# A change to a kernel

A Trainium2 kernel in raw Bass. Each change is traced through the code before it is run; then its result is given, and at the end why.

## The inputs

From the reference program:

~~~python
D_MODEL = 2048
BATCH = 1
SEQ = 256
DEPTH = 2
MIX_WIDTH = 2048
CONV_WIDTH = 1024
CONV_KERNEL = 31
MOBA_HEADS = 8
MOBA_HEAD_DIM = 128
MOBA_WIDTH = MOBA_HEADS * MOBA_HEAD_DIM
MOBA_BLOCK = 256
MOBA_TOPK = 3
MOBA_QCHUNK = 32
EVEN_IN = 3 * CONV_WIDTH + 4 * MOBA_WIDTH
DSA_HEADS = 16
DSA_HEAD_DIM = 128
DSA_WIDTH = DSA_HEADS * DSA_HEAD_DIM
Q_LORA = 512
KV_LORA = 256
IDX_HEADS = 16
IDX_DIM = 64
DSA_TOPK_MAX = 256
DSA_QCHUNK = 128
ODD_IN = Q_LORA + KV_LORA + IDX_DIM + IDX_HEADS + DSA_WIDTH
N_EVEN = (DEPTH + 1) // 2
N_ODD = DEPTH // 2
EPS = 1e-6
DEPTH_2 = 1
N_DN_HEADS = 8
DN_HEAD_DIM = 128
DN_WIDTH = N_DN_HEADS * DN_HEAD_DIM
N_FOURIER_GROUPS = 8
FOURIER_GROUP_DIM = 128
FOURIER_WIDTH = N_FOURIER_GROUPS * FOURIER_GROUP_DIM
CONV_WIDTH_2 = 5
CHUNK = 64
D_FF = 4 * D_MODEL
N_BRANCHES = 2
SPLIT_SIZES = (DN_WIDTH, DN_WIDTH, DN_WIDTH, DN_WIDTH, FOURIER_WIDTH, 4 * N_DN_HEADS, N_BRANCHES * D_MODEL)
IN_WIDTH = int(sum(SPLIT_SIZES))
def setup_inputs(seed=0):
    out = dict(first_inputs(seed))
    for name, value in second_inputs(seed + 1).items():
        if name != "x":
            out[name + "_2"] = value
    return out
def setup_inputs(seed=0):
    import zlib
    import numpy as np
    out = dict(_drawn_inputs(seed))
    spreads = {}
    factors = {'even_norm': 7.755,
     'even_b_glu': 8.0,
     'even_b_dw': 6.25,
     'even_conv_ln_g': 8.0,
     'even_conv_ln_b': 8.0,
     'even_b_pw': 7.255,
     'odd_norm': 4.294,
     'odd_q_norm': 5.846,
     'odd_kv_norm': 8.0,
     'odd_ik_ln_g': 5.805,
     'odd_ik_ln_b': 6.809,
     'g_mix_2': 4.341,
     'g_dn_head_2': 22.498,
     'g_mlp_2': 12.021,
     'g_final_2': 8.425}
    for name, (base, spread) in spreads.items():
        noise = np.random.default_rng([zlib.crc32(name.encode()), seed]).standard_normal(out[name].shape)
        drawn = base * np.exp(spread * noise) if base else spread * noise
        out[name] = jnp.asarray(drawn.astype(out[name].dtype))
    for name, factor in factors.items():
        out[name] = (out[name] * factor).astype(out[name].dtype)
    return out
~~~

## The kernel

This version passes the check below. Parts that the changes do not touch are left out, as marked.

~~~python
from contextlib import ExitStack
import numpy as np
import concourse.bass as bass
from concourse import mybir
F32 = mybir.dt.float32
F32R = mybir.dt.float32r
BF16 = mybir.dt.bfloat16
ALU = mybir.AluOpType
ACT = mybir.ActivationFunctionType
AX = mybir.AxisListType
P = 128
T = 256
TT = T // P
D = 2048
DC = D // P
EPS = 1e-6
CW = 1024
TAPS = 31
HE, DH = 8, 128
HO = 16
QL, KVL = 512, 256
IH, ID = 16, 64
TOPK = 64
HN = 8
NT = 5
FG = 8
DFF = 8192
LEVELS = 7
UK, UN = 4, 256
SLOTS = 4
GROUP = 2
ROWS = {}
def _rows():
    at = 0
    for name, n in (("even_norm", 16), ("odd_norm", 16), ("g_mix_2", 16), ("g_mlp_2", 16), ("g_final_2", 16),
                    ("even_b_glu", 16), ("even_b_dw", 8), ("even_conv_ln_g", 8), ("even_conv_ln_b", 8),
                    ("even_b_pw", 8), ("even_w_dw", 248), ("odd_q_norm", 4), ("odd_kv_norm", 2), ("g_dn_head_2", 1),
                    ("conv_w_2", 120), ("ik_g", 1), ("ik_b", 1), ("final_norm", 16)):
        ROWS[name] = at
        at += n
    return at
N_ROWS = _rows()
N_PACKS = -(-N_ROWS // P)
ZB = 56
Z_AVAL, Z_AGT, Z_AGATE, Z_Q, Z_K, Z_V, Z_BGATE = (8 * n for n in range(7))
Z_OGATE, Z_QLAT, Z_CQ, Z_CKV, Z_IQ = 0, 16, 48, 52, 16
Z_DQ, Z_DK, Z_DV, Z_DZ, Z_F, Z_DN, Z_DFT = 0, 8, 16, 24, 32, 40, 40
LINEARS = (("even_w_in", 112), ("even_w_pw", 8), ("even_w_out", 32), ("odd_w_in", 20), ("odd_w_iq", 4), ("odd_gate", 24),
           ("odd_w_qb", 8), ("odd_w_uk", 4), ("odd_w_uv", 4), ("odd_w_out", 32), ("w_in_2", 80),
           ("gates", 64), ("mix", 32), ("w_o_2", 32), ("mlp", 256))
UNIT0 = {}
_at = 0
for _name, _n in LINEARS:
    UNIT0[_name] = _at
    _at += _n
UNITS = _at
GROUPS = (("even_w_in", 28), ("even_w_pw", 4), ("even_w_out", 8), ("odd_w_in", 5), ("odd_w_iq", 4), ("odd_gate", 6),
          ("odd_w_qb", 8), ("odd_w_uk", 16), ("odd_w_uv", 8), ("odd_w_out", 8), ("w_in_2", 20),
          ("gates", 16), ("mix", 16), ("w_o_2", 8), ("mlp", 160))
GROUP0 = {}
_at = 0
for _name, _n in GROUPS:
    GROUP0[_name] = _at
    _at += _n
class Steps:
    def __init__(self, sem, names, first=0):
        self.sem = sem
        self.first = first
        self.names = list(names)
        self.n = len(self.names)
        self.index = {name: i for i, name in enumerate(self.names)}
        assert len(self.index) == self.n
    def at(self, name, r=0):
        return r * self.n + (self.index[name] + 1 + self.first)
    def done(self, r):
        return r * self.n + self.first
def four1(v):
    return v.rearrange("p (n i) -> p n i", n=4)
def flat(v):
    return v.rearrange("p d c h -> p (d c h)")
NORMS = ("even_norm", "odd_norm", "final_norm", "g_mix_2", "g_mlp_2", "g_final_2")
SPLIT_ROUND = (0, 1, None, 2, 3, 4)
XB = (0, 8, 16, 24, 32, 64)
KUS = {"even_w_in": 4, "even_w_pw": 2, "even_w_out": 4, "odd_w_in": 4, "odd_gate": 4, "odd_w_iq": 1, "odd_w_qb": 1,
       "odd_w_out": 4, "w_in_2": 4, "w_o_2": 4, "mlp": 4}
A_FREE = (0, UNIT0["even_w_out"], None, UNIT0["odd_w_out"], UNIT0["mlp"])
def build(nc, t, out):
    ctx = ExitStack()
    with ctx:
        def sb(name, shape, dt=F32):
            return ctx.enter_context(nc.sbuf_tensor(name, shape, dt))
        def sem(name):
            return ctx.enter_context(nc.semaphore(name))
        opened = []
        def steps(name, names):
            return Steps(sem(name), names)
        def rounds(name, names):
            opened.append(Steps(sem(name), names, first=1))
            return opened[-1]
        raw = sb("raw", [P, SLOTS, UK * UN])
        w_hi = sb("w_hi", [P, SLOTS, UK * UN], F32R)
        w_lo = sb("w_lo", [P, SLOTS, UK * UN], F32R)
# ... lines 103 to 106 left out
        scr = sb("scr", [P, 4, 512])
# ... lines 108 to 125 left out
        lin_ps = ctx.enter_context(nc.psum_tensor("lin_ps", [P, 4, 512], F32))
        ps = ctx.enter_context(nc.psum_tensor("ps", [P, 4, 512], F32))
        raw_in = [sem(f"raw_in{s}") for s in range(SLOTS)]
        hi_done = sem("hi_done")
        lo_done = sem("lo_done")
        unit_used = sem("unit_used")
        part_done = sem("part_done")
        group_free = sem("group_free")
# ... lines 134 to 167 left out
        qb_dve = steps("qb_dve", ["hi", "lo"])
        da_act = [steps(f"da_act{w}", ["stage", "p0", "p1", "ohi"]) for w in range(2)]
        da_pe = [rounds(f"da_pe{w}", ["s", "pt", "o"]) for w in range(2)]
        da_dve = [rounds(f"da_dve{w}", ["mask", "max", "neg", "rsum", "n0", "n1", "ptc", "olo"]) for w in range(2)]
        uv_dve = steps("uv_dve", ["gate", "hi", "lo"])
        sc_pe = steps("sc_pe", ["scal", "cum"])
        sc_act = steps("sc_act", ["b0", "b1", "e", "ln", "ea", "eg", "er"])
        sc_dve = steps("sc_dve", ["a0", "a1", "neg", "abs", "pos", "sp", "nea", "g0", "g1", "gc", "rem", "ne"])
        fo_act = steps("fo_act", ["stage", "ab", "hi"])
        fo_pe = rounds("fo_pe", ["ab", "o"])
        fo_dve = rounds("fo_dve", ["lo"])
        dn_dve = [rounds(f"dn_dve{w}", [f"cv{y}{k}" for k in range(NT) for y in range(3)]
                         + ["rn", "qn", "kn", "gb", "dsub", "dmin", "mt1", "mt2", "qk", "t0", "u0", "mm0"]
                         + [y for l in range(LEVELS - 1) for y in (f"mm{l + 1}", f"t{l + 1}", f"u{l + 1}")]
                         + [f"u{LEVELS}", "vn1a", "vn1b", "vka", "vkb", "r2a", "r2b", "vn2a", "vn2b", "o", "orn",
                            "on0", "on1", "ot", "hi", "lo"]) for w in range(2)]
        dn_act = [rounds(f"dn_act{w}", ["sl0", "sl1", "sl2", "sq", "root", "tok", "dexp"] + [f"x{l}" for l in range(LEVELS)]
                         + ["s", "qs0", "qs1", "os0", "os1", "oroot", "sz"]) for w in range(2)]
        dn_pe = [steps(f"dn_pe{w}", ["l2", "tok", "gc", "gram"] + [y for l in range(LEVELS) for y in (f"x{l}", f"tu{l}")]
                       + ["y1", "s", "ks", "qs", "y2", "o", "ot"]) for w in range(2)]
        mx_act = steps("mx_act", ["siga", "sigb", "sigc", "sigd"])
        mx_dve = steps("mx_dve", ["dng", "frg", "sum", "hi", "lo"])
        ml_dve = rounds("ml_dve", ["sq", "hi", "lo"])
        gate_half = sem("gate_half")
        sw_in = sem("sw_in")
        fin_pe = sem("fin_pe")
        fin_dve = sem("fin_dve")
        e_q, e_v, e_vt = ([z[:, 8 * w + n, :] for w in range(2)] for n in range(3))
        e_s, e_pt = ([z[:, 8 * w + n:8 * w + n + 2, :] for w in range(2)] for n in (3, 5))
        o_q = [scr[:, w, :] for w in range(2)]
        o_s, o_pt = ([z[:, 4 * w + n:4 * w + n + 2, :] for w in range(2)] for n in (48, 50))
        score = z[:, 24:26, :]
        work = z[:, 26:28, :]
        relu = z[:, 28:32, :]
        iq_st = z[:, 32, :]
        small = z[:, 36:41, :]
        small_w = small.rearrange("p a b -> p (a b)")
        addm = dmask[:].rearrange("p a b -> p (a b)").rearrange("p (q k) -> p q k", q=TT)
        ikn = z[:, 33, :]
        def four(v):
            return v.rearrange("p a (c i) -> p (a c) i", c=2)
        class Way:
            def __init__(self, w, two):
# ... lines 211 to 226 left out
        BETA, GG, GC, EG, REM, ER, NEG, AA = range(8)
        dtb = sb("dtb", [P, 2, 16])
        pk = z[:, 32:35, :].rearrange("p a b -> p (a b)")
        consts = [(tri[:], t["c_tri"]), (causal[:], t["c_causal"].bitcast(BF16))]
        def pack(name, src, c0=0, w=P):
            r, done, rows = ROWS[name], 0, src.shape[0]
            while done < rows:
                k, at = divmod(r + done, P)
                n = min(rows - done, P - at)
                consts.append((pk[at:at + n, k * P + c0:k * P + c0 + w], src[done:done + n, :]))
                done += n
# ... lines 238 to 242 left out
        for name, src in (("ik_g", "odd_ik_ln_g"), ("ik_b", "odd_ik_ln_b")):
            for c0 in (0, ID):
                pack(name, t[src].rearrange("(a p) -> a p", a=1), c0, ID)
        N_CONST = len(consts)
        block = ctx.enter_context(nc.Block())
        def units(v3):
            return v3.rearrange("p (k n) -> p k n", k=UK)
        @block.sync
        def _(sp):
            def load(u, slot, src):
                if not (isinstance(u, int) and u < SLOTS):
                    sp.wait_ge(lo_done, u - SLOTS + 1)
                sp.dma_start(units(raw[:, slot]), src).then_inc(raw_in[slot], 16)
            def stream(name, u0, groups, kus, col0=0, row0=0, per=2):
                v = t[name].rearrange("(k p) n -> p k n", p=P)
                def turn(g0, base):
                    col = g0 * UN if isinstance(g0, int) else sp.snap(g0 * UN)
                    for g in range(per):
                        for q in range(kus):
                            j = g * kus + q
                            k0 = row0 + q * UK
                            load(base + j, (u0 + j) % SLOTS,
                                 v[:, k0:k0 + UK, bass.ds(col + (col0 + g * UN), UN)])
# ... lines 266 to 273 left out
            for w in range(2):
                sp.wait_ge(at_dve[w].sem, at_dve[w].at("lo", HE // 2 - 1))
            sp.dma_start(small_w.rearrange("p (k n) -> p k n", k=DC), small_cols).then_inc(sw_in, 16)
            stream("odd_w_in", UNIT0["odd_w_in"], 3, 4, per=3)
# ... lines 278 to 286 left out
            for n in range(4):
                u = UNIT0["odd_w_uv"] + n
                sp.wait_ge(lo_done, u - SLOTS + 1)
                sp.dma_start(raw[:, n].rearrange("p (h d) -> p h d", h=8), uv[:, 8 * n:8 * n + 8, :]).then_inc(raw_in[n], 16)
            stream("odd_w_out", UNIT0["odd_w_out"], 8, 4)
            for w in range(2):
# ... lines 293 to 323 left out
        def _(pool):
            def lo(u, slot, first=False):
                pool.wait_ge(hi_done, u + 1)
                if not first:
                    pool.wait_ge(unit_used, u - SLOTS + 1)
                nc.gpsimd.tensor_tensor(w_lo[:, slot], raw[:, slot], w_hi[:, slot].bitcast(F32),
                                        ALU.subtract).then_inc(lo_done, 1)
# ... lines 331 to 339 left out
        def _(act):
# ... lines 341 to 350 left out
            def hi(u, slot, first=False):
                act.wait_ge(raw_in[slot], 16 * (u // SLOTS + 1))
                if not first:
                    act.wait_ge(unit_used, u - SLOTS + 1)
                nc.scalar.activation(w_hi[:, slot], raw[:, slot], ACT.Copy).then_inc(hi_done, 1)
            def his(u0, n):
                s0 = u0 % SLOTS
                assert n % SLOTS == 0
                with act.Fori(0, n // SLOTS) as i:
                    for s in range(SLOTS):
                        slot = (s0 + s) % SLOTS
                        act.wait_ge(raw_in[slot], i * 16 + 16 * ((u0 + s) // SLOTS + 1))
                        act.wait_ge(unit_used, i * SLOTS + (u0 + s - SLOTS + 1))
                        nc.scalar.activation(w_hi[:, slot], raw[:, slot], ACT.Copy).then_inc(hi_done, 1)
            def ahead(u0):
                for s in range(SLOTS):
                    hi(u0 + s, (u0 + s) % SLOTS, first=u0 == 0)
            def norm_squares(r, u0=None):
                for s in range(8):
                    if u0 and s == 6:
                        for n in range(3):
                            hi(u0 + n, (u0 + n) % SLOTS)
                    act.wait_ge(x_done, XB[r] + s + 1)
                    if s >= 2:
                        act.wait_ge(nr_pe.sem, nr_pe.at(f"sum{s - 2}", r))
                    nc.scalar.activation(scr[:, s % 2].rearrange("p (k n) -> p k n", k=2), x[:, 2 * s:2 * s + 2, :],
                                         ACT.Square).then_inc(nr_act.sem, 1)
                if u0:
                    hi(u0 + 3, (u0 + 3) % SLOTS)
                act.wait_ge(nr_pe.sem, nr_pe.at("sum7", r))
                act.wait_ge(bld, 3)
                nc.scalar.activation(scr[:, 0, 0:T], ps[:, 0, 0:T], ACT.Sqrt, bias=eps[:, 0:1],
                                     scale=1.0 / D).then_inc(nr_act.sem, 1)
            def norm_hi(r):
                for s in range(8):
                    act.wait_ge(nr_n.sem, nr_n.at(f"{s}", SPLIT_ROUND[r]))
                    if s == 0 and r:
                        act.wait_ge(unit_used, A_FREE[r])
                    nc.scalar.activation(a[:, 2 * s:2 * s + 2, 0, :],
                                         scr[:, 2 + s % 2].rearrange("p (k n) -> p k n", k=2),
                                         ACT.Copy).then_inc(nr_hi.sem, 1)
# ... lines 392 to 503 left out
            for half in range(2):
                with act.Fori(0, 4) as i:
                    for w in range(2):
                        r = i + 4 * half
                        if half == 0:
                            act.wait_ge(group_free, GROUP0["odd_w_uk"] + 16)
                        act.wait_ge(da_pe[w].sem, da_pe[w].done(r))
                        nc.scalar.mul(o_q[w].rearrange("p (k n) -> p k n", k=2), z[:, bass.ds(i * 4 + (Z_QLAT + 2 * w + 16 * half), 2), :],
                                      DH ** -0.5).then_inc(da_act[w].sem, 1)
# ... lines 513 to 517 left out
                    for w in range(2):
                        act.wait_ge(da_pe[w].sem, da_pe[w].at("o", r))
                        if half == 1:
                            act.wait_ge(unit_used, UNIT0["odd_w_uv"] + 2)
                        else:
                            act.wait_ge(unit_used, UNIT0["odd_w_uk"] + 4)
                        nc.scalar.activation(a[:, bass.ds(i * 4 + 2 * w, 2), 0, :], ps[:, 2 * w, :].rearrange("p (k n) -> p k n", k=2),
                                             ACT.Copy).then_inc(da_act[w].sem, 1)
            his(UNIT0["odd_w_out"], 32)
            norm_squares(2, UNIT0["w_in_2"])
# ... lines 528 to 548 left out
            def fourier(g, units):
                act.wait_ge(group_free, GROUP0["w_in_2"] + 4)
                act.wait_ge(table_in, 64)
                act.wait_ge(fo_pe.sem, fo_pe.done(g))
                nc.scalar.copy(z[:, 46, :], z[:, bass.ds(g + Z_F, 1), :].rearrange("p a n -> p (a n)")).then_inc(fo_act.sem, 1)
                act.wait_ge(fo_pe.sem, fo_pe.at("ab", g))
                nc.scalar.activation(z[:, 48:50, :], ps[:, 2, :].rearrange("p (a n) -> p a n", a=2), ACT.Copy).then_inc(fo_act.sem, 1)
                for n in range(max(units, 3)):
                    if n == 2:
                        act.wait_ge(fo_pe.sem, fo_pe.at("o", g))
                        nc.scalar.activation(b[:, bass.ds(g + 8, 1), 0, :].rearrange("p a n -> p (a n)"), ps[:, 3, 0:T],
                                             ACT.Copy).then_inc(fo_act.sem, 1)
                    if n >= units:
                        continue
                    u, slot = UNIT0["w_in_2"] + 22 + n, (n + 2) % SLOTS
                    act.wait_ge(raw_in[slot], g * 32 + 16 * (u // SLOTS + 1))
                    act.wait_ge(unit_used, g * 8 + (u - SLOTS + 1))
                    nc.scalar.activation(w_hi[:, slot], raw[:, slot], ACT.Copy).then_inc(hi_done, 1)
            with act.Fori(0, FG - 1) as g:
                fourier(g, 8)
# ... lines 569 to 572 left out
            with act.Fori(0, HN // 2) as i:
                def fill(n):
                    u, slot = u0 + n + 2, (n + 2) % SLOTS
                    act.wait_ge(raw_in[slot], i * 64 + 16 * (u // SLOTS + 1))
                    act.wait_ge(unit_used, i * 16 + (u - SLOTS + 1))
                    nc.scalar.activation(w_hi[:, slot], raw[:, slot], ACT.Copy).then_inc(hi_done, 1)
                for w in ways:
                    own, dve_sem = dn_act[w.w], dn_dve[w.w]
# ... lines 581 to 593 left out
                for w in ways:
                    own, pe_sem = dn_act[w.w], dn_pe[w.w]
                    act.wait_ge(pe_sem.sem, pe_sem.at("tok", i))
                    nc.scalar.activation(w.tok, four1(w.y_ps), ACT.Copy).then_inc(own.sem, 1)
                fill(4)
                for w in ways:
# ... lines 600 to 603 left out
                for l in range(LEVELS):
                    for w in ways:
                        own, pe_sem = dn_act[w.w], dn_pe[w.w]
                        act.wait_ge(pe_sem.sem, pe_sem.at(f"x{l}", i))
                        nc.scalar.activation(w.x, four1(w.x_ps), ACT.Copy).then_inc(own.sem, 1)
                    fill(6 + l)
                fill(13)
                for w in ways:
                    own, pe_sem = dn_act[w.w], dn_pe[w.w]
                    act.wait_ge(pe_sem.sem, pe_sem.at("s", i))
                    nc.scalar.activation(w.x[:, 0:2, :], four1(w.y_ps)[:, 0:2, :], ACT.Copy).then_inc(own.sem, 1)
                fill(14)
                for w in ways:
# ... lines 617 to 620 left out
                                             scale=dsc[:, EG, d, 1 - d, bass.ds(i * 2 + w.w, 1)]).then_inc(own.sem, 1)
                fill(15)
                for w in ways:
                    own, dve_sem = dn_act[w.w], dn_dve[w.w]
                    act.wait_ge(dve_sem.sem, dve_sem.at("o", i))
                    for c in range(TT):
                        nc.scalar.activation(w.v_dec[:, c, :], w.u[:, c, :], ACT.Square,
                                             accum_out=w.norm[:, c:c + 1]).then_inc(own.sem, 1)
                    act.wait_ge(own.sem, own.at("os1", i))
                    nc.scalar.activation(w.norm[:, 2:4], w.norm[:, 0:2], ACT.Sqrt, bias=eps[:, 0:1],
                                         scale=1.0 / P).then_inc(own.sem, 1)
                for w in ways:
                    nc.scalar.activation(w.x[:, 0:2, :].rearrange("p a n -> p (a n)"),
                                         z[:, bass.ds(i * 2 + (Z_DZ + w.w), 1), :].rearrange("p a n -> p (a n)"),
                                         ACT.Silu).then_inc(dn_act[w.w].sem, 1)
            act.wait_ge(group_free, GROUP0["gates"] + 16)
            for n in range(4):
                gate = z[:, 8 * n:8 * n + 8, :]
                nc.scalar.activation(gate, gate, ACT.Sigmoid).then_inc(mx_act.sem, 1)
            for n in (2, 3):
                hi(UNIT0["mix"] + n, n)
            his(UNIT0["mix"] + 4, 28)
            his(UNIT0["w_o_2"], 32)
            norm_squares(4, UNIT0["mlp"])
            norm_hi(4)
            his(UNIT0["mlp"] + 4, 252)
            norm_squares(5)
        @block.vector
        def _(dve):
            nc.vector.memset(ones[:], 1.0).then_inc(bld, 1)
            nc.vector.memset(eps[:], EPS).then_inc(bld, 1)
            nc.vector.memset(one[:], 1.0).then_inc(bld, 1)
            for s in range(8):
                dve.wait_ge(tp_pe, 1 + s)
                nc.vector.tensor_copy(x[:, 2 * s:2 * s + 2, :],
                                      ps[:, 1 + s % 3, :].rearrange("p (k n) -> p k n", k=2)).then_inc(x_done, 1)
            dve.wait_ge(tp_pe, 9)
            nc.vector.tensor_copy(vec[:, 0:4 * P], ps[:, 0, :]).then_inc(tp_ev, 1)
            nc.vector.tensor_copy(vec[:, 4 * P:N_ROWS], lin_ps[:, 0, 0:N_ROWS - 4 * P]).then_inc(tp_ev, 1)
            def norm(r, last=False):
                g0 = ROWS[NORMS[r]]
                dve.wait_ge(nr_act.sem, nr_act.at("root", r))
                dve.wait_ge(x_done, XB[r] + 8)
                dve.wait_ge(tp_ev, 2)
                nc.vector.reciprocal(rstd[:], scr[:, 0, 0:T]).then_inc(nr_rs.sem, 1)
                dve.wait_ge(nr_rs.sem, nr_rs.at("rstd", r))
                R = SPLIT_ROUND[r]
                for s in range(8):
                    pair = x[:, 2 * s:2 * s + 2, :]
                    t2 = pair if R is None else scr[:, 2 + s % 2].rearrange("p (k n) -> p k n", k=2)
                    if R is not None and s >= 2:
                        dve.wait_ge(nr_lo.sem, nr_lo.at(f"{s - 2}", R))
                    for k in range(2):
                        c = 2 * s + k
                        m = nc.vector.scalar_tensor_tensor(out=t2[:, k, :], in0=x[:, c, :], scalar=vec[:, g0 + c:g0 + c + 1],
                                                           in1=rstd[:], op0=ALU.mult, op1=ALU.mult)
                    if R is None:
                        m.then_inc(x_done, 1)
                        continue
                    m.then_inc(nr_n.sem, 1)
                    if last:
                        dve.wait_ge(nr_n.sem, nr_n.at(f"{s}", R))
                        nc.vector.tensor_copy(z[:, 2 * s:2 * s + 2, :], t2).then_inc(nr_lo.sem, 1)
                    else:
                        dve.wait_ge(nr_hi.sem, nr_hi.at(f"{s}", R))
                        nc.vector.tensor_tensor(a[:, 2 * s:2 * s + 2, 1, :], t2, a[:, 2 * s:2 * s + 2, 0, :].bitcast(F32),
                                                ALU.subtract).then_inc(nr_lo.sem, 1)
            def halves(parity):
                return lin_ps[:, 2 * parity:2 * parity + 2, :].rearrange("p m (s n) -> p m n s", s=2)
            def to_z(name, n, z0, per=2, u=0, g=0):
                kus, u0, g0 = KUS[name], UNIT0[name] + u, GROUP0[name] + g
                def turn(used, zb):
                    for k in range(per):
                        dve.wait_ge(unit_used, used + (k + 1) * kus)
                        nc.vector.tensor_reduce(z[:, bass.ds(zb + 2 * k, 2), :], halves((g0 + k) % 2), AX.X,
                                                ALU.add).then_inc(group_free, 1)
                if n <= per:
                    turn(u0, z0)
                else:
                    with dve.Fori(0, n // per) as i:
                        turn(i * (per * kus) + u0, i * (2 * per) + z0)
            def to_x(name, u=0, g=0):
                u0, g0 = UNIT0[name] + u, GROUP0[name] + g
                with dve.Fori(0, 4) as i:
                    for k in range(2):
                        dve.wait_ge(unit_used, i * 8 + (u0 + 4 * (k + 1)))
                        tmp = scr[:, 2 + k].rearrange("p (m n) -> p m n", m=2)
                        nc.vector.tensor_reduce(tmp, halves((g0 + k) % 2), AX.X, ALU.add).then_inc(group_free, 1)
                        dve.wait_ge(group_free, i * 2 + (g0 + k + 1))
                        xs = x[:, bass.ds(i * 4 + 2 * k, 2), :]
                        nc.vector.tensor_tensor(xs, xs, tmp, ALU.add).then_inc(x_done, 1)
            norm(0)
            to_z("even_w_in", 8, 0)
            def even_out(g):
                dve.wait_ge(unit_used, 4 * g + 4)
                nc.vector.tensor_reduce(z[:, 2 * g:2 * g + 2, :], halves(g % 2), AX.X, ALU.add).then_inc(group_free, 1)
            with dve.Fori(0, 4) as i:
                dve.wait_ge(cv_act.sem, cv_act.at("sig1", i))
# ... lines 719 to 733 left out
                for k in range(2, TAPS):
                    if k in (6, 14, 21, 29):
                        n = (6, 14, 21, 29).index(k)
                        dve.wait_ge(unit_used, i * 16 + (32 + 4 * n + 4))
                        nc.vector.tensor_reduce(z[:, bass.ds(i * 8 + (16 + 2 * n), 2), :], halves(n % 2), AX.X, ALU.add).then_inc(group_free, 1)
                    for c in range(2):
                        dve.wait_ge(cv_dve.sem, cv_dve.at(f"tap{k - 1}{c}", i))
# ... lines 741 to 763 left out
            for s in range(4):
                dve.wait_ge(ln_act.sem, ln_act.at(f"hi{s}"))
                nc.vector.tensor_tensor(b[:, 8 + 2 * s:8 + 2 * s + 2, 1, :], z[:, Z_AGT + 2 * s:Z_AGT + 2 * s + 2, :],
                                        b[:, 8 + 2 * s:8 + 2 * s + 2, 0, :].bitcast(F32), ALU.subtract).then_inc(ln_dve.sem, 1)
            even_out(26)
            even_out(27)
            for g in range(4):
                G = GROUP0["even_w_pw"] + g
                dve.wait_ge(unit_used, UNIT0["even_w_pw"] + 2 * g + 2)
                dve.wait_ge(ln_act.sem, ln_act.at("agate"))
                if g >= 1:
                    dve.wait_ge(pw_dve.sem, pw_dve.at("lo", g - 1))
                tmp = scr[:, 0].rearrange("p (m n) -> p m n", m=2)
                nc.vector.tensor_reduce(tmp, halves(G % 2), AX.X, ALU.add).then_inc(group_free, 1)
                dve.wait_ge(group_free, G + 1)
                for k in range(2):
# ... lines 780 to 785 left out
                dve.wait_ge(pw_dve.sem, pw_dve.at("hi", g))
# ... lines 787 to 905 left out
            with dve.Fori(0, 4) as i:
                for k in range(2):
                    g = i * 2 + k
                    G = g + GROUP0["odd_w_qb"]
# ... lines 910 to 914 left out
                    dve.wait_ge(qb_dve.sem, qb_dve.at("hi", g))
# ... lines 916 to 925 left out
            for half in range(2):
# ... lines 927 to 953 left out
                for g4 in range(4):
                    g = 4 * half + g4
                    G = GROUP0["odd_w_uv"] + g
# ... lines 957 to 961 left out
                        dve.wait_ge(uv_dve.sem, uv_dve.at("lo", g - 1))
# ... lines 963 to 969 left out
                    dve.wait_ge(uv_dve.sem, uv_dve.at("hi", g))
# ... lines 971 to 1001 left out
            with dve.Fori(0, FG) as g:
                for n in range(2):
                    dve.wait_ge(unit_used, g * 8 + (UNIT0["w_in_2"] + 16 + 4 * n + 4))
                    nc.vector.tensor_reduce(z[:, bass.ds(g * 4 + 2 * n, 2), :], halves((GROUP0["w_in_2"] + n) % 2), AX.X,
                                            ALU.add).then_inc(group_free, 1)
                    if n == 0:
                        dve.wait_ge(fo_act.sem, fo_act.at("hi", g))
                        bg = b[:, bass.ds(g + 8, 1), :, :].rearrange("p a s n -> p (a s) n")
                        nc.vector.tensor_tensor(bg[:, 1, :], ps[:, 3, 0:T], bg[:, 0, :].bitcast(F32), ALU.subtract).then_inc(fo_dve.sem, 1)
            two = lambda v: v.rearrange("p (c i) -> p c i", c=2).unsqueeze(1).broadcast_to([P, 2, 2, P])
            dc = lambda v: v.rearrange("p (d c) i -> p d c i", d=2)
            idb = ident[:].unsqueeze(1).broadcast_to([P, 4, P])
            with dve.Fori(0, HN // 2) as i:
                h = [i * 2 + w.w for w in ways]
                def per(n, w):
                    return dsc[:, n, :, :, bass.ds(h[w.w], 1)].rearrange("p d c h -> p (d c) h").broadcast_to([P, 4, P])
                def col(n, d, c, w):
                    return dsc[:, n, d, c, bass.ds(h[w.w], 1)]
                def gates_out(n):
                    G = GROUP0["gates"] + n
                    dve.wait_ge(unit_used, i * 16 + (UNIT0["gates"] + 4 * n + 4))
                    place, parts = z[:, bass.ds(i * 2 + 8 * n, 2), :], halves(G % 2)
                    nc.vector.tensor_scalar(place, parts[:, :, :, 0], 0.0, None, ALU.add).then_inc(gate_half, 1)
                    dve.wait_ge(gate_half, i * 4 + (n + 1))
                    nc.vector.tensor_tensor(place, place, parts[:, :, :, 1], ALU.add).then_inc(group_free, 1)
                for w in ways:
                    own = dn_dve[w.w]
                    if w.w == 0:
                        dve.wait_ge(group_free, i * 4 + (GROUP0["w_in_2"] + 20))
                        dve.wait_ge(fo_dve.sem, fo_dve.done(FG))
                    dve.wait_ge(own.sem, own.done(i))
                    dve.wait_ge(dn_act[w.w].sem, dn_act[w.w].done(i))
                    src = [z[:, bass.ds(h[w.w] + 8 * y, 1), :].rearrange("p a n -> p (a n)") for y in range(3)]
                    dst = (w.qk_feat[:, 0, :], w.qk_feat[:, 1, :], w.v_feat)
                    tap = lambda k, y: vec[:, bass.ds(h[w.w] + (ROWS["conv_w_2"] + 24 * k + 8 * y), 1)]
                    for y in range(3):
                        nc.vector.tensor_scalar(dst[y], src[y], tap(2, y), None, ALU.mult).then_inc(own.sem, 1)
                    for n, (k, o0, i0, m) in enumerate(((0, 2, 0, T - 2), (1, 1, 0, T - 1), (3, 0, 1, T - 1), (4, 0, 2, T - 2))):
                        for y in range(3):
# ... lines 1041 to 1052 left out
                for w in ways:
                    own = dn_dve[w.w]
                    dve.wait_ge(dn_pe[w.w].sem, dn_pe[w.w].at("gc", i))
                    dve.wait_ge(own.sem, own.at("kn", i))
                    nc.vector.tensor_tensor(w.decay, four1(w.x_ps), per(GC, w), ALU.subtract).then_inc(own.sem, 1)
                    dve.wait_ge(own.sem, own.at("dsub", i))
                    nc.vector.scalar_tensor_tensor(out=w.decay, in0=w.decay, scalar=0.0, in1=dmask[:], op0=ALU.min,
# ... lines 1060 to 1074 left out
                for l in range(LEVELS):
                    if l < LEVELS - 1:
                        for w in ways:
                            dve.wait_ge(dn_pe[w.w].sem, dn_pe[w.w].at(f"x{l}", i))
                            nc.vector.tensor_tensor(dc(w.mm), dc(w.m), lmask[:, l + 1, :, :].unsqueeze(2).broadcast_to([P, 2, 2, P]),
                                                    ALU.mult).then_inc(dn_dve[w.w].sem, 1)
                    if l in (2, 6):
                        gates_out(l // 4 + 1)
                    for w in ways:
# ... lines 1084 to 1086 left out
                        if l < LEVELS - 1:
                            nc.vector.tensor_tensor(w.t, w.t, four1(w.x_ps), ALU.subtract).then_inc(own.sem, 1)
                        nc.vector.tensor_tensor(w.u, w.u, four1(w.y_ps), ALU.subtract).then_inc(own.sem, 1)
                for w in ways:
                    own = dn_dve[w.w]
# ... lines 1092 to 1116 left out
                    nc.vector.reciprocal(w.norm[:, 4:6], w.norm[:, 2:4]).then_inc(own.sem, 1)
                    dve.wait_ge(own.sem, own.at("orn", i))
                    for c in range(TT):
                        nc.vector.tensor_scalar(w.u[:, c, :], w.u[:, c, :], w.norm[:, 4 + c:5 + c], None, ALU.mult).then_inc(own.sem, 1)
                for w in ways:
                    own = dn_dve[w.w]
                    dve.wait_ge(dn_pe[w.w].sem, dn_pe[w.w].at("ot", i))
                    dve.wait_ge(dn_act[w.w].sem, dn_act[w.w].at("sz", i))
                    tmp = w.v_dec[:, 2:4, :].rearrange("p a n -> p (a n)")
                    nc.vector.scalar_tensor_tensor(out=tmp, in0=w.x_ps[:, 0:T], scalar=vec[:, ROWS["g_dn_head_2"]:ROWS["g_dn_head_2"] + 1],
                                                   in1=w.x[:, 0:2, :].rearrange("p a n -> p (a n)"), op0=ALU.mult, op1=ALU.mult).then_inc(own.sem, 1)
                    dve.wait_ge(own.sem, own.at("ot", i))
                    bh = b[:, bass.ds(h[w.w], 1), :, :].rearrange("p a s n -> p (a s) n")
                    nc.vector.tensor_copy(bh[:, 0, :], tmp).then_inc(own.sem, 1)
                    dve.wait_ge(own.sem, own.at("hi", i))
                    nc.vector.tensor_tensor(bh[:, 1, :], tmp, bh[:, 0, :].bitcast(F32), ALU.subtract).then_inc(own.sem, 1)
                gates_out(3)
            own, at = mx_dve.sem, mx_dve.at
            with dve.Fori(0, 4) as i:
                for k in range(2):
                    r = i * 2 + k
                    up, fr = (scr[:, 2 * k + n].rearrange("p (m n) -> p m n", m=2) for n in range(2))
                    for n, (v, y) in enumerate(((up, "dn"), (fr, "fr"))):
                        dve.wait_ge(unit_used, i * 8 + (UNIT0["mix"] + 4 * k + 2 * n + 2))
                        if k == 0 and n == 0:
                            dve.wait_ge(mx_act.sem, mx_act.at("sigd"))
                            dve.wait_ge(dn_dve[1].sem, dn_dve[1].done(HN // 2))
                        nc.vector.tensor_reduce(v, halves((GROUP0["mix"] + n) % 2), AX.X, ALU.add).then_inc(group_free, 1)
                        dve.wait_ge(group_free, i * 4 + (GROUP0["mix"] + 2 * k + n + 1))
                        nc.vector.tensor_tensor(v, v, z[:, bass.ds(i * 2 + (16 * k + 8 * n), 2), :], ALU.mult).then_inc(own, 1)
                    dve.wait_ge(own, at("frg", r))
                    nc.vector.tensor_tensor(fr, up, fr, ALU.add).then_inc(own, 1)
                    dve.wait_ge(own, at("sum", r))
                    aa = a[:, bass.ds(i * 4 + 2 * k, 2), :, :]
                    nc.vector.tensor_copy(aa[:, :, 0, :], fr).then_inc(own, 1)
                    dve.wait_ge(own, at("hi", r))
                    nc.vector.tensor_tensor(aa[:, :, 1, :], fr, aa[:, :, 0, :].bitcast(F32), ALU.subtract).then_inc(own, 1)
            to_x("w_o_2")
            norm(4)
            for ph in range(4):
                g0 = GROUP0["mlp"] + 16 * ph
                with dve.Fori(0, 4) as i:
                    for k in range(2):
                        r = i * 2 + (k + 8 * ph)
                        dve.wait_ge(unit_used, i * 8 + (UNIT0["mlp"] + 64 * ph + 4 * (k + 1)))
                        tmp = scr[:, 2 * k].rearrange("p (m n) -> p m n", m=2)
                        tm2 = scr[:, 2 * k + 1].rearrange("p (m n) -> p m n", m=2)
                        bb = b[:, bass.ds(i * 4 + 2 * k, 2), :, :]
                        if k == 0:
                            dve.wait_ge(ml_dve.sem, ml_dve.done(r))
                        nc.vector.tensor_reduce(tmp, halves((g0 + k) % 2), AX.X, ALU.add).then_inc(group_free, 1)
                        dve.wait_ge(group_free, i * 2 + (g0 + k + 1))
                        nc.vector.scalar_tensor_tensor(out=tm2, in0=tmp, scalar=0.0, in1=tmp, op0=ALU.max, op1=ALU.mult).then_inc(ml_dve.sem, 1)
                        dve.wait_ge(ml_dve.sem, ml_dve.at("sq", r))
                        nc.vector.tensor_copy(bb[:, :, 0, :], tm2).then_inc(ml_dve.sem, 1)
                        dve.wait_ge(ml_dve.sem, ml_dve.at("hi", r))
                        nc.vector.tensor_tensor(bb[:, :, 1, :], tm2, bb[:, :, 0, :].bitcast(F32), ALU.subtract).then_inc(ml_dve.sem, 1)
                to_x("mlp", u=64 * ph + 32, g=16 * ph + 8)
            norm(5, last=True)
# ... lines 1176 to 1179 left out
        def _(pe):
# ... lines 1181 to 1194 left out
                dst = (ps, lin_ps)[k // 4][:, 0, (k % 4) * P:(k % 4) * P + rows]
                m = nc.tensor.transpose(dst, pk[0:rows, k * P:(k + 1) * P], ident[0:rows, 0:rows])
            m.then_inc(tp_pe, 1)
            pe.wait_ge(tp_ev, 2)
            pe.wait_ge(bld, 3)
            def norm_sums(r):
                for s in range(8):
                    pe.wait_ge(nr_act.sem, nr_act.at(f"sq{s}", r))
                    for k in range(2):
                        m = nc.tensor.matmul(ps[:, 0, 0:T], ones[:], scr[:, s % 2, k * T:(k + 1) * T],
                                             start=(s == 0 and k == 0), stop=(s == 7 and k == 1))
                    m.then_inc(nr_pe.sem, 1)
            def linear(u0, g0, n, kus, src, k0=0, waits=None, per=2):
                slots = lambda j: [(u0 + j * kus + q) % SLOTS for q in range(kus)]
                def turn(u, g, w=None, first=False):
                    for j in range(per):
                        run(u + j * kus, slots(j), g + j, (g0 + j) % 2, src, k0, w if j == 0 else None, not (first and g0 == 0))
                turn(u0, g0, waits, first=True)
                if n > per:
                    with pe.Fori(1, n // per) as i:
                        turn(i * (per * kus) + u0, i * per + g0)
            def product(u, g, parity, q, n, slot, src, k0, wait, free):
                if q == 0 and free:
                    pe.wait_ge(group_free, g - 1)
                pe.wait_ge(lo_done, u + 1)
                hi = w_hi[:, slot].rearrange("p (k n) -> p k n", k=UK)
                lo = w_lo[:, slot].rearrange("p (k n) -> p k n", k=UK)
                for k in range(UK):
                    kk = k0 + q * UK + k
                    if wait:
                        wait(q * UK + k)
                    for m in range(2):
                        acc = lin_ps[:, 2 * parity + m, :]
                        nc.tensor.matmul(acc, hi[:, k, m * P:(m + 1) * P], src[:, kk].rearrange("p s n -> p (s n)"),
                                         start=(q == 0 and k == 0), stop=False)
                        last = nc.tensor.matmul(acc[:, 0:T], lo[:, k, m * P:(m + 1) * P], src[:, kk, 0, :],
                                                start=False, stop=(q == n - 1 and k == UK - 1))
                last.then_inc(unit_used, 1)
            def run(u, slots, g, parity, src, k0, wait, free):
                for q, slot in enumerate(slots):
                    product(u + q, g, parity, q, len(slots), slot, src, k0, wait, free)
            def normed(r):
                def wait(c):
                    if c % 2 == 0:
                        pe.wait_ge(nr_lo.sem, nr_lo.at(f"{c // 2}", SPLIT_ROUND[r]))
                return wait
# ... lines 1241 to 1255 left out
            def ln_ready(c):
                if c % 2 == 0:
                    pe.wait_ge(ln_dve.sem, ln_dve.at(f"lo{c // 2}"))
            linear(UNIT0["even_w_pw"], GROUP0["even_w_pw"], 4, 2, b, k0=8, waits=ln_ready, per=4)
            with pe.Fori(0, HE // 2) as i:
                for w in range(2):
# ... lines 1262 to 1282 left out
            def cat_ready(c):
                if c == 0:
                    pe.wait_ge(pw_dve.sem, pw_dve.at("lo", 3))
                if c >= 8:
                    pe.wait_ge(at_dve[c % 2].sem, at_dve[c % 2].at("lo", (c - 8) // 2))
            linear(UNIT0["even_w_out"], GROUP0["even_w_out"], 8, 4, b, waits=cat_ready)
            norm_sums(1)
# ... lines 1290 to 1319 left out
            def cq_ready(c):
                if c == 0:
                    pe.wait_ge(od_dve.sem, od_dve.at("cqlo"))
# ... lines 1323 to 1340 left out
            for n in range(4):
                u = UNIT0["odd_w_uk"] + n
                hi = w_hi[:, n].rearrange("p (k n) -> p k n", k=UK)
                lo = w_lo[:, n].rearrange("p (k n) -> p k n", k=UK)
                pe.wait_ge(lo_done, u + 1)
                for j in range(4):
                    h = 4 * n + j
                    G = GROUP0["odd_w_uk"] + h
                    pe.wait_ge(group_free, G - 1)
                    pe.wait_ge(qb_dve.sem, qb_dve.at("lo", h // 2))
                    for m in range(2):
                        acc = lin_ps[:, 2 * (G % 2) + m, :]
# ... lines 1353 to 1355 left out
            for half in range(2):
# ... lines 1357 to 1379 left out
                for n in range(2 * half, 2 * half + 2):
# ... lines 1381 to 1386 left out
                    for j in range(2):
                        G = GROUP0["odd_w_uv"] + 2 * n + j
                        pe.wait_ge(group_free, G - 1)
                        for m in range(2):
                            h = 2 * j + m
                            acc = lin_ps[:, 2 * (G % 2) + m, :]
                            for k in range(2):
                                src = a[:, 2 * (4 * (n % 2) + h) + k]
                                nc.tensor.matmul(acc, hi[:, h, k * P:(k + 1) * P], src.rearrange("p s n -> p (s n)"), start=(k == 0), stop=False)
                                last = nc.tensor.matmul(acc[:, 0:T], lo[:, h, k * P:(k + 1) * P], src[:, 0, :], start=False, stop=(k == 1))
                        last.then_inc(unit_used if j == 1 else part_done, 1)
            def o_ready(c):
                if c == 0:
                    pe.wait_ge(uv_dve.sem, uv_dve.at("lo", 7))
            linear(UNIT0["odd_w_out"], GROUP0["odd_w_out"], 8, 4, b, waits=o_ready)
            norm_sums(2)
# ... lines 1403 to 1417 left out
            def fourier(g, groups):
                def unit(n):
                    product(g * 8 + (UNIT0["w_in_2"] + 20 + n), g * 2 + (GROUP0["w_in_2"] + 5 + n // 4),
                            (GROUP0["w_in_2"] + 5 + n // 4) % 2, n % 4, 4, n % 4, a, 0, None, True)
# ... lines 1422 to 1426 left out
                pe.wait_ge(fo_act.sem, fo_act.at("ab", g))
                pe.wait_ge(fo_dve.sem, fo_dve.done(g))
                for q in range(TT):
                    for s in range(2):
# ... lines 1431 to 1438 left out
            with pe.Fori(0, HN // 2) as i:
                def fill(n):
                    g, q = n // 4, n % 4
                    product(i * 16 + (UNIT0["gates"] + n), i * 4 + (GROUP0["gates"] + g), (GROUP0["gates"] + g) % 2,
                            q, 4, q, a, 0, None, True)
                def after(w, engine, name):
                    st = (dn_act if engine == "act" else dn_dve)[w.w]
                    pe.wait_ge(st.sem, st.at(name, i))
# ... lines 1447 to 1449 left out
                for w in ways:
                    after(w, "act", "sq")
                    nc.tensor.matmul(w.x_ps, ones[:], w.sq.rearrange("p a n -> p (a n)"), start=True, stop=True).then_inc(dn_pe[w.w].sem, 1)
                fill(3)
                for w in ways:
# ... lines 1455 to 1507 left out
                    for d in range(2):
                        m = nc.tensor.matmul(blk(w.x_ps, d), w.u[:, 2 * d + 1 - d, :], w.r[:, d, :], start=True, stop=True)
                    m.then_inc(dn_pe[w.w].sem, 1)
                fill(15)
                for w in ways:
                    after(w, "dve", "vn2b")
                    after(w, "act", "qs1")
                    for c in range(TT):
                        for d in range(2):
                            m = nc.tensor.matmul(blk(w.y_ps, c), w.qk[:, 2 * d + c, :], w.v_new[:, 2 * d + c, :], start=(d == 0), stop=(d == 1))
                    m.then_inc(dn_pe[w.w].sem, 1)
                for w in ways:
                    after(w, "dve", "on1")
                    for c in range(TT):
                        m = nc.tensor.transpose(blk(w.x_ps, c), w.u[:, c, :], ident[:])
                    m.then_inc(dn_pe[w.w].sem, 1)
            u0, g0 = UNIT0["mix"], GROUP0["mix"]
            for w in range(2):
                pe.wait_ge(dn_dve[w].sem, dn_dve[w].done(HN // 2))
            pe.wait_ge(fo_dve.sem, fo_dve.done(FG))
            with pe.Fori(0, 8) as g:
                run(g * 4 + u0, [0, 1], g * 2 + g0, g0 % 2, b, 0, None, True)
                run(g * 4 + (u0 + 2), [2, 3], g * 2 + (g0 + 1), (g0 + 1) % 2, b, 8, None, True)
            def mix_ready(c):
                if c % 2 == 0:
                    pe.wait_ge(mx_dve.sem, mx_dve.at("lo", c // 2))
            linear(UNIT0["w_o_2"], GROUP0["w_o_2"], 8, 4, a, waits=mix_ready)
            norm_sums(4)
            for ph in range(4):
                def hid_ready(c):
                    if c % 2 == 0:
                        pe.wait_ge(ml_dve.sem, ml_dve.at("lo", 8 * ph + c // 2))
                linear(UNIT0["mlp"] + 64 * ph, GROUP0["mlp"] + 16 * ph, 8, 4, a, waits=normed(4) if ph == 0 else None)
                linear(UNIT0["mlp"] + 64 * ph + 32, GROUP0["mlp"] + 16 * ph + 8, 8, 4, b, waits=hid_ready)
            norm_sums(5)
            for s in range(8):
                pe.wait_ge(nr_lo.sem, nr_lo.at(f"{s}", SPLIT_ROUND[5]))
                if s >= 2:
                    pe.wait_ge(fin_dve, s - 1)
                for q in range(TT):
                    for k in range(2):
                        m = nc.tensor.transpose(ps[:, 2 + s % 2, q * T + k * P:q * T + (k + 1) * P], z[:, 2 * s + k, q * P:(q + 1) * P], ident[:])
                m.then_inc(fin_pe, 1)
def _bfloat16(v):
    return (v.astype(np.float32).view(np.uint32) >> 16).astype(np.uint16)
def _tables():
    i = np.arange(P)
# ... lines 1555 to 1577 left out
def kernel(**inputs):
# ... lines 1579 to 1582 left out
    for name, a in {**inputs, **_tables()}.items():
# ... lines 1584 to 1587 left out
        t[name] = nc.dram_tensor(f"in_{name}", a.shape, mybir.dt.from_np(a.dtype), kind="ExternalInput").ap()
    out = nc.dram_tensor("out_x", (T, D), F32, kind="ExternalOutput").ap()
# ... lines 1590 to 1593 left out
~~~

## The check

Each version is built for the chip and then run in the instruction-level simulator with its race detector on. The run must end, and the outputs must be finite and agree with the reference within bounds. A version can fail by a data race, a semaphore race, a deadlock, NaN or inf, wrong values, a read of memory that it has not written, or a refusal by the build. The simulator fills memory that was never written with NaN and refuses most reads of bytes that still belong to an earlier tile.

## Change 1, to the kernel above

~~~diff
--- before.py
+++ after.py
@@ -186,7 +186,8 @@
         dn_pe = [steps(f"dn_pe{w}", ["l2", "tok", "gc", "gram"] + [y for l in range(LEVELS) for y in (f"x{l}", f"tu{l}")]
                        + ["y1", "s", "ks", "qs", "y2", "o", "ot"]) for w in range(2)]
         mx_act = steps("mx_act", ["siga", "sigb", "sigc", "sigd"])
-        mx_dve = steps("mx_dve", ["dng", "frg", "sum", "hi", "lo"])
+        mx_dve = steps("mx_dve", ["frg", "sum"])
+        mx_hi = steps("mx_hi", ["hi"])
         ml_dve = rounds("ml_dve", ["sq", "hi", "lo"])
         gate_half = sem("gate_half")
         sw_in = sem("sw_in")
@@ -639,8 +640,16 @@
                 nc.scalar.activation(gate, gate, ACT.Sigmoid).then_inc(mx_act.sem, 1)
             for n in (2, 3):
                 hi(UNIT0["mix"] + n, n)
-            his(UNIT0["mix"] + 4, 28)
-            his(UNIT0["w_o_2"], 32)
+            bank = 2 * (1 - GROUP0["mix"] % 2)
+            with act.Fori(0, 8) as i:
+                for n in range(4):
+                    u = UNIT0["mix"] + 4 + n
+                    act.wait_ge(raw_in[n], i * 16 + 16 * (u // SLOTS + 1))
+                    act.wait_ge(unit_used, i * SLOTS + (u - SLOTS + 1))
+                    nc.scalar.activation(w_hi[:, n], raw[:, n], ACT.Copy).then_inc(hi_done, 1)
+                act.wait_ge(mx_dve.sem, mx_dve.at("sum", i))
+                nc.scalar.activation(a[:, bass.ds(i * 2, 2), 0, :], lin_ps[:, bank:bank + 2, 0:T], ACT.Copy).then_inc(mx_hi.sem, 1)
+            his(UNIT0["w_o_2"] + 4, 28)
             norm_squares(4, UNIT0["mlp"])
             norm_hi(4)
             his(UNIT0["mlp"] + 4, 252)
@@ -1135,22 +1144,22 @@
             with dve.Fori(0, 4) as i:
                 for k in range(2):
                     r = i * 2 + k
-                    up, fr = (scr[:, 2 * k + n].rearrange("p (m n) -> p m n", m=2) for n in range(2))
-                    for n, (v, y) in enumerate(((up, "dn"), (fr, "fr"))):
-                        dve.wait_ge(unit_used, i * 8 + (UNIT0["mix"] + 4 * k + 2 * n + 2))
-                        if k == 0 and n == 0:
-                            dve.wait_ge(mx_act.sem, mx_act.at("sigd"))
-                            dve.wait_ge(dn_dve[1].sem, dn_dve[1].done(HN // 2))
-                        nc.vector.tensor_reduce(v, halves((GROUP0["mix"] + n) % 2), AX.X, ALU.add).then_inc(group_free, 1)
-                        dve.wait_ge(group_free, i * 4 + (GROUP0["mix"] + 2 * k + n + 1))
-                        nc.vector.tensor_tensor(v, v, z[:, bass.ds(i * 2 + (16 * k + 8 * n), 2), :], ALU.mult).then_inc(own, 1)
+                    up = scr[:, k].rearrange("p (m n) -> p m n", m=2)
+                    g_up, g_fr = (z[:, bass.ds(i * 2 + (16 * k + 8 * n), 2), :] for n in range(2))
+                    dve.wait_ge(unit_used, i * 8 + (UNIT0["mix"] + 4 * k + 2))
+                    if k == 0:
+                        dve.wait_ge(mx_act.sem, mx_act.at("sigd"))
+                        dve.wait_ge(dn_dve[1].sem, dn_dve[1].done(HN // 2))
+                    dn, fr = (lin_ps[:, 2 * n:2 * n + 2, 0:T] for n in (GROUP0["mix"] % 2, 1 - GROUP0["mix"] % 2))
+                    nc.vector.tensor_tensor(up, dn, g_up, ALU.mult).then_inc(group_free, 1)
+                    dve.wait_ge(unit_used, i * 8 + (UNIT0["mix"] + 4 * k + 4))
+                    nc.vector.tensor_tensor(fr, fr, g_fr, ALU.mult).then_inc(own, 1)
                     dve.wait_ge(own, at("frg", r))
-                    nc.vector.tensor_tensor(fr, up, fr, ALU.add).then_inc(own, 1)
-                    dve.wait_ge(own, at("sum", r))
+                    dve.wait_ge(group_free, i * 4 + (GROUP0["mix"] + 2 * k + 1))
+                    nc.vector.tensor_tensor(fr, fr, up, ALU.add).then_inc(own, 1)
+                    dve.wait_ge(mx_hi.sem, mx_hi.at("hi", r))
                     aa = a[:, bass.ds(i * 4 + 2 * k, 2), :, :]
-                    nc.vector.tensor_copy(aa[:, :, 0, :], fr).then_inc(own, 1)
-                    dve.wait_ge(own, at("hi", r))
-                    nc.vector.tensor_tensor(aa[:, :, 1, :], fr, aa[:, :, 0, :].bitcast(F32), ALU.subtract).then_inc(own, 1)
+                    nc.vector.tensor_tensor(aa[:, :, 1, :], fr, aa[:, :, 0, :].bitcast(F32), ALU.subtract).then_inc(group_free, 1)
             to_x("w_o_2")
             norm(4)
             for ph in range(4):
@@ -1213,6 +1222,21 @@
                 if n > per:
                     with pe.Fori(1, n // per) as i:
                         turn(i * (per * kus) + u0, i * per + g0)
+            def product_256(u, g, parity, q, n, slot, src, k0):
+                if q == 0:
+                    pe.wait_ge(group_free, g - 1)
+                pe.wait_ge(lo_done, u + 1)
+                hi = w_hi[:, slot].rearrange("p (k n) -> p k n", k=UK)
+                lo = w_lo[:, slot].rearrange("p (k n) -> p k n", k=UK)
+                for k in range(UK):
+                    kk = k0 + q * UK + k
+                    for m in range(2):
+                        acc = lin_ps[:, 2 * parity + m, 0:T]
+                        wh, wl = (w[:, k, m * P:(m + 1) * P] for w in (hi, lo))
+                        nc.tensor.matmul(acc, wh, src[:, kk, 0, :], start=(q == 0 and k == 0), stop=False)
+                        nc.tensor.matmul(acc, wh, src[:, kk, 1, :], start=False, stop=False)
+                        last = nc.tensor.matmul(acc, wl, src[:, kk, 0, :], start=False, stop=(q == n - 1 and k == UK - 1))
+                last.then_inc(unit_used, 1)
             def product(u, g, parity, q, n, slot, src, k0, wait, free):
                 if q == 0 and free:
                     pe.wait_ge(group_free, g - 1)
@@ -1526,11 +1550,13 @@
                 pe.wait_ge(dn_dve[w].sem, dn_dve[w].done(HN // 2))
             pe.wait_ge(fo_dve.sem, fo_dve.done(FG))
             with pe.Fori(0, 8) as g:
-                run(g * 4 + u0, [0, 1], g * 2 + g0, g0 % 2, b, 0, None, True)
-                run(g * 4 + (u0 + 2), [2, 3], g * 2 + (g0 + 1), (g0 + 1) % 2, b, 8, None, True)
+                for q in range(2):
+                    product_256(g * 4 + (u0 + q), g * 2 + g0, g0 % 2, q, 2, q, b, 0)
+                for q in range(2):
+                    product_256(g * 4 + (u0 + 2 + q), g * 2 + (g0 + 1), (g0 + 1) % 2, q, 2, 2 + q, b, 8)
             def mix_ready(c):
                 if c % 2 == 0:
-                    pe.wait_ge(mx_dve.sem, mx_dve.at("lo", c // 2))
+                    pe.wait_ge(group_free, GROUP0["mix"] + 2 * (c // 2) + 2)
             linear(UNIT0["w_o_2"], GROUP0["w_o_2"], 8, 4, a, waits=mix_ready)
             norm_sums(4)
             for ph in range(4):
~~~

### Trace

1. The diff, hunk by hunk.
 - Semaphores: `mx_dve` shrinks to `["frg", "sum"]`, and `mx_hi` is new with one step.
 - ACT: `his(mix+4, 28)` and `his(w_o_2, 32)` become an eight-trip loop of four weight copies plus one PSUM copy into `a[..., 0, :]`, then `his(w_o_2+4, 28)`.
 - DVE: products and sum run on `lin_ps[..., 0:T]`. `up` is in `scr[:, k]`, `fr` is updated in place in PSUM, and `group_free` is raised by the dn product and by the lo subtract.
 - PE: new `product_256` puts three matmuls into columns 0:T.
 - PE: the mix loop calls it, and `mix_ready` waits on `group_free`.

2. Constants. Summing `LINEARS` gives `UNIT0`: gates 328, mix 392, w_o_2 424, mlp 456. Summing `GROUPS` gives `GROUP0`: gates 115, mix 131, w_o_2 147. 131 is odd, so dn groups have parity 1 (banks 2,3) and fr groups parity 0 (banks 0,1). ACT's `bank = 2 * (1 - 131 % 2)` is 0. DVE's `dn` takes n=1 and `fr` n=0. All three engines agree on the banks.

3. Semaphore counts. Per r, `mx_dve` rises by two (frg, sum), so `at("frg", r)` = 2r+1 and `at("sum", r)` = 2r+2. `mx_hi.at("hi", r)` = r+1, with one ACT increment per trip. `group_free` gains two per r, 16 in all, ending at 147 as `GROUPS` requires. The old `"lo"` and `"hi"` names have no printed use left. Lines left out of the sync block are unchanged and not judged.

4. ACT weight units. Does the regrouping skip or repeat a unit? The last `fill(14)` and `fill(15)` at i=3 give 328+48+16 = 392 and 393, taking the hidden `u0` as gates. `hi(mix+2)` and `hi(mix+3)` give 394, 395. The new loop covers 396+4i..399+4i: 396..399 at i=0, 408..411 at i=3, 424..427 at i=7. Then `his(428, 28)` reaches 455, and `norm_squares(4, 456)` continues. 396 is divisible by 4, so slot n is right; the `raw_in` target at i=0 is 16*(99+1)=1600, rising 16 per trip. No gap.

5. Deadlock: ACT now blocks on DVE between weight batches. Trip i, n=3 waits `unit_used` ≥ 396+4i, which is PE finishing fr of r=i. PE's dn(i) waits `group_free` ≥ 130+2i, met by dn(i-1). PE's fr(i) waits 131+2i, met by the lo subtract of r=i-1, which needs `mx_hi` = i, raised by ACT at the end of trip i-1. At i=0 the needed 131 comes from the gates groups. Weights for r=i are units 392+4i.., copied in ACT trip i-1 ahead of its `sum` wait. At i=7 the batch is w_o_2's first four, needing `unit_used` up to 424, the end of mix. That batch waits on nothing after its own PSUM copy, so every edge points backwards and no cycle appears.

6. PE accumulation. `start=(q == 0 and k == 0)` falls on the first matmul in each bank m. The Trainium skill's PSUM page says `first_mm` clears the written bits over the whole 2 KiB bank, then overwrites its columns. The later hi·lo and lo·hi matmuls hit the same 0:T columns with bits set, so they add. The old layout kept hi·lo in columns T:2T for a halves reduce; now all three terms are in 0:T, and columns T:2T, stale, are never read for mix. Each group consists of q=0,1 into banks m=0,1; source chunks are `k0 + q*4 + k`, 0..7 for dn and 8..15 for fr. The values agree with the replaced sum.

7. Could PE overwrite fr while ACT or DVE still reads it? fr(r+1) waits `group_free` ≥ 133+2r, which needs the lo subtract of r. That subtract follows `dve.wait_ge(mx_hi.sem, mx_hi.at("hi", r))`, so ACT's read has completed as well. dn(r+1) waits 132+2r, the dn product of r. Closed for r=0 (133, 132) and r=6 (145, 144).

8. Could ACT and DVE collide in banks 0,1? ACT reads after `mx_dve.at("sum", i)`, when the add has completed; DVE then touches nothing until `mx_hi`. Meanwhile PE may write dn(r+1), in banks 2,3 only. There is no shared bank at one time.

9. Same-engine hazards on DVE. The add reads `fr` and `up`: `at("frg", r)` covers the first, and `group_free` ≥ 131+2r+1 the second, whose increment is on the product that wrote `up`. The subtract reads the add's output; no direct `sum` wait is there, but `mx_hi` implies ACT saw `sum`. Rewriting `scr[:, k]` at r+2 comes after the `mx_hi` wait of r, which implies that the add finished.

10. Removed waits and scr. Old code wrote all four scr planes; new writes 0 and 1. At k=0 the waits on `sigd` and `dn_dve[1].done(HN // 2)` remain, so plane 0 is entered under the old guards and plane 1 later. Afterwards `norm_squares(4)` writes planes 0 and 1 only after `x_done` from `to_x("w_o_2")`, behind all mix work on DVE. `to_x` uses planes 2 and 3.

11. Operand rules. VectorE reads at most one PSUM tensor per instruction: dn with z, fr with z, fr with scr, fr with `a`. All comply. PSUM writes are fp32 through `lin_ps`. ACT may read PSUM, and its output is `a`'s hi plane, the same kind of F32R Copy as in `norm_hi`. Shapes are [P,2,256] on every side. GpSimd gets no PSUM operand.

12. `a` as seen by its readers and writers. ACT's first write to `a` follows `sum(0)`, which follows `unit_used` ≥ 396, after all gates products that read `a`. `mix_ready(c)` waits 131+2(c/2)+2, the lo subtract of r=c/2: 133 for c=0, 147 for c=14. The subtract itself waited on ACT's hi, so both planes are ready. Group 147 reuses banks 2,3 under `group_free` ≥ 146, and group 148 banks 0,1 under 147. Both banks are released by then.

13. Weighing. No fault found. The riskiest access is ACT's read of `fr` in PSUM between DVE's in-place add and PE's next fr group; it is closed by `mx_dve.at("sum", i)` before it and, behind it, by the `mx_hi` wait ahead of the subtract that raises `group_free`. What remains open is lines left out and builder behaviour. The forecast is that the version will pass.

Verdict before the run: it passes the check (chance of passing: 90 in 100).

### Result

The version passed the check. It also gave the right result on a Trainium2 chip.

## Why change 1 passed

A near version failed with a data race:

~~~text
PsumBankConflict: PSUM bank conflict (core 0): PE WRITE(lin_ps) and the earlier DVE READ(lin_ps) both use PSUM bank 0, partitions 0-31, and nothing orders them: the earlier instruction is DVE instruction #1415 and engine PE is only synchronized with DVE instructions through #1414.
Prior Instruction I-6347 : DVE TensorTensor out=[dt.float32@scr_set:[[2048, 128], [1, 512]]] in=[dt.float32@lin_ps_set:[[2048, 128], [512, 2], [1, 256]], dt.float32@z_set:R[DVE_tmp_6354][[14336, 128], [1, 512]]] op=AluOpType.mult  update:S[group_free]++1
[cut]
~~~

From that version to this one:

~~~diff
--- before.py
+++ after.py
@@ -641,4 +641,5 @@
             for n in (2, 3):
                 hi(UNIT0["mix"] + n, n)
+            bank = 2 * (1 - GROUP0["mix"] % 2)
             with act.Fori(0, 8) as i:
                 for n in range(4):
@@ -648,5 +649,5 @@
                     nc.scalar.activation(w_hi[:, n], raw[:, n], ACT.Copy).then_inc(hi_done, 1)
                 act.wait_ge(mx_dve.sem, mx_dve.at("sum", i))
-                nc.scalar.activation(a[:, bass.ds(i * 2, 2), 0, :], lin_ps[:, 2:4, 0:T], ACT.Copy).then_inc(mx_hi.sem, 1)
+                nc.scalar.activation(a[:, bass.ds(i * 2, 2), 0, :], lin_ps[:, bank:bank + 2, 0:T], ACT.Copy).then_inc(mx_hi.sem, 1)
             his(UNIT0["w_o_2"] + 4, 28)
             norm_squares(4, UNIT0["mlp"])
@@ -1150,5 +1151,5 @@
                         dve.wait_ge(mx_act.sem, mx_act.at("sigd"))
                         dve.wait_ge(dn_dve[1].sem, dn_dve[1].done(HN // 2))
-                    dn, fr = lin_ps[:, 0:2, 0:T], lin_ps[:, 2:4, 0:T]
+                    dn, fr = (lin_ps[:, 2 * n:2 * n + 2, 0:T] for n in (GROUP0["mix"] % 2, 1 - GROUP0["mix"] % 2))
                     nc.vector.tensor_tensor(up, dn, g_up, ALU.mult).then_inc(group_free, 1)
                     dve.wait_ge(unit_used, i * 8 + (UNIT0["mix"] + 4 * k + 4))
~~~

The change could most easily have broken in the choice of PSUM banks. `product_256` takes its banks from `g0 % 2`. Summing `GROUPS` gives `GROUP0["mix"]` = 131, which is odd, so dn groups use banks 2,3 and fr groups banks 0,1. DVE follows with `for n in (GROUP0["mix"] % 2, 1 - GROUP0["mix"] % 2)`, and ACT with `bank = 2 * (1 - GROUP0["mix"] % 2)`, which is 0.

The near version fixed `dn, fr = lin_ps[:, 0:2, 0:T], lin_ps[:, 2:4, 0:T]`. Its dn product therefore read banks 0,1, which PE fills with fr. PE's fr group r waits for `group_free` ≥ 131 + 2r; the dn product of r raises it only to 132 + 2r. Nothing orders that read with the fr write. The message shows this: a DVE multiply of `lin_ps` by `z` into `scr`, #1415, against a PE write in bank 0, with PE synchronized through #1414. #1414 is likely the preceding `group_free` increment, from gates or the previous lo subtract.

The counts come from the code, the conflict from the message. The Trainium skill's PSUM page also makes two engines on one bank and quadrant at once a hardware error.

The trace in hindsight. The forecast was right. Step 2 decided it: it summed the group counts to 131, placed dn in banks 2,3 and fr in banks 0,1, and matched PE, DVE and ACT, which is exactly what the near version got wrong. Step 7 gave the PE waits, 132 + 2r for dn(r+1) and 133 + 2r for fr(r+1), that protect those banks.



Step 13 named ACT's read of `fr` as the riskiest access; the near run failed earlier, at DVE's dn read. Step 4 took a left-out `u0` as the gates units; the pass agrees with it. The pass in the simulator and the right result on the chip settle the doubt about left-out lines and builder behaviour for this case.

To carry over. When a change replaces a parity helper by direct PSUM slices, sum the group offset, take its parity, and check that every reading engine names the bank that PE fills. Then check that the semaphore value PE awaits before refilling that bank includes the last reader.
